# A change to a kernel

A Trainium2 kernel in Tile. Each change is traced through the code before it is run; then its result is given, and at the end why.

## The inputs

From the reference program:

~~~python
D_MODEL = 1024
BATCH = 1
SEQ = 512
DEPTH = 1
ML_HEADS = 4
ML_HEAD_DIM = 128
ML_WIDTH = ML_HEADS * ML_HEAD_DIM
ML_CHUNK = 128
CONV_WIDTH = 4
ATT_Q_HEADS = 8
ATT_KV_HEADS = 2
ATT_HEAD_DIM = 64
ATT_WIDTH = ATT_Q_HEADS * ATT_HEAD_DIM
ATT_KV_WIDTH = ATT_KV_HEADS * ATT_HEAD_DIM
WINDOW = 128
ROPE_THETA = 10000.0
D_MIX = ML_WIDTH + ATT_WIDTH
COL_SIZES = (2 * ML_WIDTH, ML_WIDTH, ML_WIDTH, ML_HEADS, ML_HEADS, ATT_WIDTH, ATT_KV_WIDTH, ATT_KV_WIDTH)
SPLIT_POINTS = tuple(sum(COL_SIZES[:i + 1]) for i in range(len(COL_SIZES) - 1))
D_IN_PROJ = sum(COL_SIZES)
N_GROUPS = 4
EXPERTS_PER_GROUP = 8
N_EXPERTS = N_GROUPS * EXPERTS_PER_GROUP
TOP_K_INNER = 2
D_EXPERT = 256
LN_EPS = 1e-5
ALPHA = (2.0 * DEPTH) ** 0.25
BETA = (8.0 * DEPTH) ** -0.25
kernel_name = "hymba_mlstm_swa_hiermoe_deepnorm"
~~~

The reference program's inputs, by name, type and shape:

~~~text
x: float32 [1, 512, 1024]
w_in: float32 [1, 1024, 2824]
conv_w: float32 [1, 4, 1024]
conv_b: float32 [1, 1024]
mlstm_gate_bias: float32 [1, 2, 4]
mlstm_norm_w: float32 [1, 512]
attn_sinks: float32 [1, 8]
w_out: float32 [1, 1024, 1024]
ln1_w: float32 [1, 1024]
ln1_b: float32 [1, 1024]
w_group_router: float32 [1, 1024, 4]
b_group_router: float32 [1, 4]
w_expert_router: float32 [1, 1024, 32]
b_expert_router: float32 [1, 32]
w_exp_gate: float32 [1, 32, 1024, 256]
w_exp_up: float32 [1, 32, 1024, 256]
w_exp_down: float32 [1, 32, 256, 1024]
ln2_w: float32 [1, 1024]
ln2_b: float32 [1, 1024]
~~~

## The kernel

This version passes the check below. Parts that the changes do not touch are left out, as marked.

~~~python
from itertools import chain
import numpy as np
import concourse.bass as bass
import concourse.tile as tile
from concourse import mybir
from concourse._compat import with_exitstack
from concourse.masks import make_identity
F32 = mybir.dt.float32
F32R = mybir.dt.float32r
BF16 = mybir.dt.bfloat16
F16 = mybir.dt.float16
I32 = mybir.dt.int32
U32 = mybir.dt.uint32
AF = mybir.ActivationFunctionType
OP = mybir.AluOpType
AX = mybir.AxisListType
ENG = mybir.EngineType
T = 512
DM = 1024
NCH = 4
P = 128
DIN = 2824
NE = 32
DE = 256
CAP = 64
NBLK = 48
ALPHA = 2.0 ** 0.25
EPS = 1e-5
BIG = 200000.0
SLOT = 1056
N0, NM, NR, NX = 12, 18, 10, 0
XPAIRS = 1
NV = 2
def ap_of(src, offset, dims):
    return bass.AP(tensor=src.tensor, offset=src.offset + offset, ap=dims)
@with_exitstack
def layer_kernel(ctx, tc, x, w_in, conv_w, conv_b, gate_bias, norm_w, sinks, w_out, ln1_w, ln1_b,
                 w_gr, b_gr, w_er, b_er, w_gate, w_up, w_down, ln2_w, ln2_b, cos_t, sin_t, out,
                 dbg=None):
    nc = tc.nc
    V, A, G, TE, SP = nc.vector, nc.scalar, nc.gpsimd, nc.tensor, nc.sync
    C = ctx.enter_context(tc.tile_pool(name="consts", bufs=1))
    W = ctx.enter_context(tc.tile_pool(name="small", bufs=2))
    PS = ctx.enter_context(tc.tile_pool(name="psum", bufs=1, space=bass.MemoryType.PSUM))
    DR = ctx.enter_context(tc.tile_pool(name="dram", bufs=1, space=bass.MemoryType.DRAM))
    ctx.enter_context(tc.manual_schedule(engines={ENG.SP}))
    pools = {}
    def open_pool(key, n, size, side):
        cm = tc.tile_pool(name=key, bufs=n, side=side, reuse_waits="tile")
        pools[key] = (cm, cm.__enter__(), size)
    def close_pool(key):
        pools.pop(key)[0].__exit__(None, None, None)
    def slot(name, dt=F32, pool="mix"):
        _, p_, n = pools[pool]
        return p_.tile([P, n], dt, tag="s", name=name)
    free = []
    def open_ring(key, n, side):
        open_pool(key, n, DM, side)
        free.extend([key] * n)
    def rslot(name):
        key = free.pop(0)
        return slot(name, pool=key)[:, :DM], key
    open_ring("ring0", N0, "left")
    open_pool("mix", NM, SLOT, "left")
    open_pool("wr", NR, SLOT, "left")
    open_pool("xt", 8, DM, "right")
    def bank(name, n=512, tag="m"):
        return PS.tile([P, n], F32, tag=tag, name=name, bufs={"m": 4, "t": 2, "pj": 2}[tag])
    def show(name, ap):
        if dbg is not None and name in dbg:
            SP.dma_start(dbg[name], ap)
    x2 = x.rearrange("b s d -> (b s) d")
    o2 = out.rearrange("b s d -> (b s) d")
    win = w_in[0]
    yd = DR.tile([2 * T, DM], F32, name="yd")
    COLS = [(2048, 264), (2312, 256), (2568, 256)] + [(256 * i, 256) for i in range(8)]
    raws = {}
    def load_w(i):
        c0, n = COLS[i]
        r = []
        for h in range(2):
            t = slot("wraw", pool="wr")[:, :4 * n].rearrange("p (j n) -> p j n", j=4)
            SP.dma_start(t, ap_of(win, h * 512 * DIN + c0, [[DIN, P], [P * DIN, 4], [1, n]]))
            r.append(t)
        raws[i] = r
    xc = []
    for c in range(NCH):
        t = slot("xc")[:, :DM]
        SP.dma_start(t, x2[c * P:(c + 1) * P])
        xc.append(t)
        if c == 0:
            load_w(0)
    ident = C.tile([P, P], F32, name="ident")
    make_identity(nc, ident)
    def bload(t, src, n):
        G.dma_start(t, ap_of(src, 0, [[0, P], [1, n]]))
        return t
    gbias = bload(C.tile([P, 8], F32, name="gbias"), gate_bias, 8)
    def par(*steps):
        steps = list(steps)
        while steps:
            for g in list(steps):
                if next(g, True):
                    steps.remove(g)
    def split(hi, lo, src, eng=V):
        A.activation(hi, src, AF.Copy)
        eng.tensor_tensor(lo, src, hi, op=OP.subtract)
    def mm3(o, lh, ll, rh, rl, start, stop):
        TE.matmul(o, lh, rh, start=start, stop=False)
        TE.matmul(o, ll, rh, start=False, stop=False)
        TE.matmul(o, lh, rl, start=False, stop=stop)
    def rsqrt(o, v, n):
        G.tensor_scalar(o, v, EPS, None, op0=OP.add)
        G.tensor_tensor(o, o, mhalf[:, 0:n], op=OP.pow)
    def ln_apply(xin, st, w, b, xo):
        mv = W.tile([P, 2], F32, name="lnmv")
        V.bn_aggr(mv, st)
        rs = W.tile([P, 1], F32, name="lnrs")
        rsqrt(rs, mv[:, 1:2], 1)
        for h in range(2):
            hs = slice(h * 512, (h + 1) * 512)
            V.scalar_tensor_tensor(xin[:, hs], xin[:, hs], mv[:, 0:1], w[:, hs], op0=OP.subtract,
                                   op1=OP.mult)
            V.scalar_tensor_tensor(xo[:, hs], xin[:, hs], rs, b[:, hs], op0=OP.mult, op1=OP.add)
    xh = [slot("xh", F32R, "xt").rearrange("p (j n) -> p j n", j=2) for _ in range(4)]
    xl = [slot("xl", F32R, "xt").rearrange("p (j n) -> p j n", j=2) for _ in range(4)]
    def x_t(c):
        for g in range(2):
            p_ = bank("xt", tag="t").rearrange("p (j n) -> p j n", j=4)
            for j in range(4):
                k = g * 4 + j
                TE.transpose(p_[:, j], xc[c][:, k * P:(k + 1) * P], ident)
            for h in range(2):
                q = g * 2 + h
                split(xh[q][:, :, c * P:(c + 1) * P], xl[q][:, :, c * P:(c + 1) * P],
                      p_[:, 2 * h:2 * h + 2])
    ws = {}
    def split_w(i):
        raw = raws.pop(i)
        n = COLS[i][1]
        r = []
        for h in range(2):
            hi = slot("wh", F32R, "wr")[:, :4 * n].rearrange("p (j n) -> p j n", j=4)
            lo = slot("wl", F32R, "wr")[:, :4 * n].rearrange("p (j n) -> p j n", j=4)
            split(hi, lo, raw[h])
            r.append((hi, lo))
        ws[i] = r
    def xs_mm(o, i, c):
        for j in range(8):
            hi, lo = ws[i][j // 4]
            cs = slice(c * P, (c + 1) * P)
            mm3(o, xh[j // 2][:, j % 2, cs], xl[j // 2][:, j % 2, cs], hi[:, j % 4], lo[:, j % 4],
                j == 0, j == 7)
    tq = {}
# ... lines 155 to 157 left out
    gates = C.tile([P, NCH, 8], F32, name="gates")
    def unit_att(i, c):
        n = COLS[i][1]
        off = [0, 264, 520][i]
        p_ = bank("pj", tag="pj")
        xs_mm(p_[:, :n], i, c)
        if i == 0:
            tq[c] = slot("tq")
            V.tensor_add(gates[:, c], p_[:, 0:8], gbias)
            A.copy(tq[c][:, 8:264], p_[:, 8:264])
        elif i == 1:
            A.copy(tq[c][:, off:off + n], p_[:, :n])
        else:
            A.copy(tq[c][:, off:648], p_[:, :648 - off])
            A.copy(av[:, c], p_[:, 648 - off:n])
    qk = [slot("qk")[:, :DM].rearrange("p (j n) -> p j n", j=2) for _ in range(4)]
    def qk_of(m):
        return qk[m // 2][:, m % 2]
    def unit_qk(m):
        i, half = 3 + m // 2, m % 2
        p_ = bank("pj", tag="pj")
        for j in range(8):
            hi, lo = ws[i][j // 4]
            a = hi[:, j % 4, half * P:(half + 1) * P]
            b = lo[:, j % 4, half * P:(half + 1) * P]
            mm3(p_, a, b, xh[j // 2][:, j % 2], xl[j // 2][:, j % 2], j == 0, j == 7)
        cv = slot("conv")
        acc, th = cv[:, 0:T], cv[:, T:2 * T]
        A.activation(acc, p_, AF.Identity, bias=cb[:, m:m + 1], scale=cw[:, 3, m:m + 1])
        for j in range(3):
            s = 3 - j
            V.scalar_tensor_tensor(acc[:, s:], p_[:, :T - s], cw[:, j, m:m + 1], acc[:, s:],
                                   op0=OP.mult, op1=OP.add)
        A.activation(th, acc, AF.Tanh, scale=0.5)
        V.scalar_tensor_tensor(qk_of(m), th, 1.0, acc, op0=OP.add, op1=OP.mult)
    va = [slot("va")[:, :2 * 516].rearrange("p (c h d) -> p c h d", c=2, h=4) for _ in range(2)]
    og = [slot("og")[:, :DM].rearrange("p (c n) -> p c n", c=2) for _ in range(2)]
    for t in va:
        V.memset(t[:, :, :, 128:129], 1.0)
    def unit_v(i, h):
        hf = i - 7
        p_ = bank("pj", tag="pj").rearrange("p (c n) -> p c n", c=2)
        for a in range(2):
            xs_mm(p_[:, a], i, 2 * h + a)
        A.copy(va[h][:, :, 2 * hf:2 * hf + 2, 0:128], p_.rearrange("p c (h d) -> p c h d", h=2))
    def unit_o(i, h):
        hf = i - 9
        hs = slice(hf * 256, (hf + 1) * 256)
        p_ = bank("pj", tag="pj").rearrange("p (c n) -> p c n", c=2)
        for a in range(2):
            xs_mm(p_[:, a], i, 2 * h + a)
        A.activation(og[h][:, :, hs], p_, AF.Tanh, scale=0.5)
        V.scalar_tensor_tensor(og[h][:, :, hs], og[h][:, :, hs], 1.0,
                               nw[:, None, hs].to_broadcast([P, 2, 256]), op0=OP.add, op1=OP.mult)
    kT = slot("kT")[:, :DM].rearrange("p (v n) -> p v n", v=2)
    attT = [slot("attT")[:, :DM].rearrange("p (c g n) -> p c g n", c=2, g=4) for _ in range(2)]
    rq, pr, den = {}, {}, {}
    def rope(c):
        s = slot("rope")
        rq[c] = s
        q4 = tq[c][:, 8:520].rearrange("p (h t d) -> p h t d", h=8, t=2)
        k4 = tq[c][:, 520:648].rearrange("p (h t d) -> p h t d", h=2, t=2)
        o4 = s[:, 0:512].rearrange("p (h t d) -> p h t d", h=8, t=2)
        rt = slot("rtmp")
        u4 = rt[:, 0:512].rearrange("p (h t d) -> p h t d", h=8, t=2)
        cs = cosd[:, c].rearrange("p (t d) -> p t d", t=2)
        sn = sind[:, c].rearrange("p (t d) -> p t d", t=2)
        G.tensor_mul(o4, q4, cs[:, None].to_broadcast([P, 8, 2, 32]))
        for t in range(2):
            G.tensor_mul(u4[:, :, t], q4[:, :, 1 - t], sn[:, None, t].to_broadcast([P, 8, 32]))
        G.tensor_add(o4, o4, u4)
        w4 = rt[:, 512:768].rearrange("p (a v t d) -> p a v t d", a=2, v=2, t=2)
        G.tensor_mul(w4[:, 0], k4, cs[:, None].to_broadcast([P, 2, 2, 32]))
        for t in range(2):
            G.tensor_mul(w4[:, 1, :, t], k4[:, :, 1 - t], sn[:, None, t].to_broadcast([P, 2, 32]))
        kr = s[:, 512:768].rearrange("p (v u d) -> p v u d", v=2, u=2)
        for u in range(2):
            G.tensor_add(kr[:, :, u], w4[:, 0].rearrange("p v t d -> p v (t d)"),
                         w4[:, 1].rearrange("p v t d -> p v (t d)"))
    def att_t(c):
        s = rq[c]
        p_ = bank("qt", tag="t").rearrange("p (j n) -> p j n", j=4)
        for j in range(4):
            TE.transpose(p_[:, j], s[:, j * P:(j + 1) * P], ident)
        A.copy(attT[c // 2][:, c % 2], p_)
        p2 = bank("kt", tag="t").rearrange("p (j n) -> p j n", j=4)
        for v in range(2):
            TE.transpose(p2[:, v], s[:, 512 + v * P:512 + (v + 1) * P], ident)
        A.copy(kT[:, :, c * P:(c + 1) * P], p2[:, 0:2])
    def att_s(c, v):
        if v == 0:
            pr[c] = slot("pr")[:, :DM].rearrange("p (h n) -> p h n", h=8)
            den[c] = W.tile([P, 5, 8], F32, name="den")
# ... lines 251 to 253 left out
        for a in range(2):
            for b in range(2):
                h = 4 * v + 2 * a + b
                rows = slice(64 * b, 64 * b + 64)
                o = pe[b][:, a] if c else pe[b][:, a, 1]
                TE.matmul(o, attT[c // 2][rows, c % 2, h // 2], kT[rows, v, k0:(c + 1) * P], start=True, stop=True)
        smv = sm.rearrange("p (a b) n -> p b a n", b=2)
        for b in range(2):
            if c:
                A.copy(smv[:, b], pe[b][:, :, 0])
            else:
                G.memset(smv[:, b], -1e30)
        for b in range(2):
# ... lines 267 to 282 left out
    def att_p(c, v):
        p_ = bank("pt", tag="t").rearrange("p (h n) -> p h n", h=4)
        for h in range(4):
            TE.transpose(p_[:, h], pr[c][:, 4 * v + h], ident)
        t = slot("pT")[:, :DM].rearrange("p (t h n) -> p t h n", t=2, h=4)
        pT[c, v] = t
        V.tensor_mul(t[:, 1], p_, triu[:, None].to_broadcast([P, 4, P]))
        if c:
            V.tensor_mul(t[:, 0], p_, kprev[:, None].to_broadcast([P, 4, P]))
    def att_o(c):
        p_ = bank("av")
        for t in ((0, 1) if c else (1,)):
            for v in range(2):
                TE.matmul(p_[64 * v:64 * v + 64], av[:, c - 1 + t, 64 * v:64 * v + 64],
                          pT[c, v][:, t].rearrange("p h n -> p (h n)"),
                          start=(t == 0 or c == 0), stop=(t == 1))
        A.copy(attT[c // 2][:, c % 2], p_.rearrange("p (g n) -> p g n", g=4))
    rows = slot("rows")
    lfp = rows[:, 768:896].rearrange("p (c h) -> p c h", c=NCH)
    ip = rows[:, 896:1024].rearrange("p (c h) -> p c h", c=NCH)
    V.memset(lfp, 0.0)
    V.memset(ip, 0.0)
    row = [rows[:, i * P:(i + 1) * P] for i in range(6)]
    mcol = C.tile([P, 4], F32, name="mcol")
    tok = C.tile([P, 4, NCH, 4], F32, name="tok")
    dec = C.tile([P, NCH, 4], F32, name="dec")
    V.memset(mcol, 0.0)
    def gates_lf():
        f = gates[:, :, 4:8]
        u = W.tile([P, NCH, 4], F32, name="glf")
        V.scalar_tensor_tensor(u, f, -1.0, f, op0=OP.mult, op1=OP.min)
        A.activation(u, u, AF.Exp)
        A.activation(u, u, AF.Ln, bias=1.0)
        V.scalar_tensor_tensor(lfp[:, :, 0:4], f, 0.0, u, op0=OP.min, op1=OP.subtract)
        V.tensor_copy(ip[:, :, 0:4], gates[:, :, 0:4])
    def gates_rows():
        l2 = lfp.rearrange("p c h -> p (c h)")
        p_ = bank("gr", tag="t")
# ... lines 321 to 334 left out
        V.tensor_tensor(ab, ab, cm, op=OP.add)
# ... lines 336 to 340 left out
    def gates_tok():
        p_ = bank("gt", tag="t").rearrange("p (q n) -> p q n", q=4)
        for q, r in enumerate((1, 3, 4, 5)):
            TE.transpose(p_[:, q], row[r], ident)
        V.tensor_copy(tok, p_.rearrange("p q (c h) -> p q c h", c=NCH)[:, :, :, 0:4])
        V.tensor_scalar(tok[:, 3], tok[:, 3], 0.25 * 128.0 ** -0.5, None, op0=OP.mult)
        p2 = bank("gd", tag="t")
        TE.matmul(p2[:, 0:P], mcol[:, 2:3].to_broadcast([P, P]), ident, start=True, stop=True)
        V.tensor_copy(dec, p2[:, 0:P].rearrange("p (c h) -> p c h", c=NCH)[:, :, 0:4])
    st = {}
    hml = {}
    def ml_w(c):
        p_ = bank("mw").rearrange("p (h n) -> p h n", h=4)
        TE.matmul(p_, identb, negm[:, None].to_broadcast([P, 4, P]), start=True, stop=False)
        for h in range(4):
            r = 32 * c + h
            TE.matmul(p_[:, h], ident[:, r:r + 1].to_broadcast([P, P]), row[2], start=False, stop=h == 3)
        st[c] = slot("st")[:, :DM].rearrange("p (t h n) -> p t h n", t=2, h=4)
        for h in range(4):
            A.activation(st[c][:, 0, h], p_[:, h], AF.Exp, bias=tok[:, 0, c, h:h + 1])
    def ml_s(c):
        p_ = bank("ms").rearrange("p (h n) -> p h n", h=4)
        cs = slice(c * P, (c + 1) * P)
# ... lines 364 to 373 left out
    def ml_n(c):
        cs = slice(c * P, (c + 1) * P)
# ... lines 376 to 380 left out
        sm = W.tile([P, 4, 4], F32, name="mls")
# ... lines 382 to 401 left out
        bs = W.tile([P, 4, 6], F32, name="mlb")
        mv = W.tile([P, 4, 2], F32, name="mlmv")
# ... lines 404 to 410 left out
    def ml_g(c):
        hc = hml[c // 2][:, c % 2].rearrange("p h d -> p (h d)")
        V.tensor_mul(hc, hc, og[c // 2][:, c % 2])
# ... lines 414 to 427 left out
    def part(e, i):
        src = (w_gate, w_up, w_down)[i // 2][0]
        a = src[e] if isinstance(e, int) else src[bass.ds(e, 1)].rearrange("o k n -> (o k) n")
        a = a.rearrange("(p j) n -> p j n", p=P)
        return a[:, i - 4] if i >= 4 else a[:, 4 * (i % 2):4 * (i % 2) + 4]
    def load_part(e, i):
        t, key = rslot("we")
        keys.append(key)
        if i < 4:
            t = t.rearrange("p (j n) -> p j n", j=4)
        SP.dma_start(t, part(e, i))
        return t
    keys = []
    def release(p, down):
        free.extend(keys[12 * p + 8:12 * p + 12] if down else keys[12 * p:12 * p + 8])
    loads = [(p, i, b) for p in range(16) for i in range(6) for b in range(2)]
    pairs = {p: ([], []) for p in range(16)}
    def prefetch(n):
        while loads and n > 0:
            p, i, b = loads.pop(0)
            pairs[p][b].append(load_part(2 * p + b, i))
            n -= 1
    def load_pair(es):
        r = ([], [])
        for i in range(6):
            for b in range(2):
                r[b].append(load_part(es[b], i))
        return r
    def need(i):
        if i not in raws:
            load_w(i)
        split_w(i)
# ... lines 460 to 467 left out
    identb = C.tile([P, P], BF16, name="identb")
    G.tensor_copy(identb, ident)
    onesb = C.tile([P, P], BF16, name="onesb")
    G.memset(onesb, 1.0)
    def tri(name, mult, op, dt=F32, val=1.0, fill=0.0):
        t = C.tile([P, P], F32, name=name) if dt == F32 else W.tile([P, P], F32, name="trif", bufs=1)
        G.memset(t, val)
        G.affine_select(t, t, pattern=[[mult, P]], compare_op=op, fill=fill, base=0,
                        channel_multiplier=-mult)
        if dt == F32:
            return t
        u = C.tile([P, P], dt, name=name)
        G.tensor_copy(u, t)
        return u
    sink = bload(C.tile([P, 8], F32, name="sink"), sinks, 8)
# ... lines 483 to 487 left out
    cw = C.tile([P, 4, 8], F32, name="cw")
    for j in range(4):
        G.dma_start(cw[:, j], ap_of(conv_w, j * DM, [[1, P], [P, 8]]))
    cb = C.tile([P, 8], F32, name="cb")
# ... lines 492 to 496 left out
    ntriu = C.tile([P, P], F32, name="ntriu")
    G.tensor_scalar(ntriu, triu, -1.0, None, op0=OP.mult)
    kprev = C.tile([P, P], F32, name="kprev")
# ... lines 500 to 502 left out
    rw = C.tile([P, 8, 36], F32, name="rw")
    G.dma_start(rw[:, :, 0:4], ap_of(w_gr, 0, [[4, P], [4 * P, 8], [1, 4]]))
    G.dma_start(rw[:, :, 4:36], ap_of(w_er, 0, [[32, P], [32 * P, 8], [1, 32]]))
    rb = C.tile([P, 36], F32, name="rb")
    G.dma_start(rb[:, 0:4], ap_of(b_gr, 0, [[0, P], [1, 4]]))
    G.dma_start(rb[:, 4:36], ap_of(b_er, 0, [[0, P], [1, 32]]))
    mhalf = C.tile([P, 4], F32, name="mhalf")
    G.memset(mhalf, -0.5)
    iot = C.tile([P, 2 * P], F32, name="iot")
    G.iota(iot, pattern=[[1, 2 * P]], base=0, channel_multiplier=0, allow_small_or_imprecise_dtypes=True)
    iot64 = C.tile([P, 7], F32, name="iot64")
    G.iota(iot64, pattern=[[64, 7]], base=64, channel_multiplier=0, allow_small_or_imprecise_dtypes=True)
    destc = C.tile([P, NCH, 2], F32, name="destc")
    G.iota(destc, pattern=[[P, NCH], [T, 2]], base=1, channel_multiplier=1,
           allow_small_or_imprecise_dtypes=True)
    zt = slot("zt")[:, :DM]
# ... lines 519 to 571 left out
    x1, x1h, x1l, amh, mlm, pys = [], [], [], {}, {}, {}
    def pair_of(d, c, name):
        if c // 2 not in d:
            d[c // 2] = [slot(name, F32R)[:, :DM].rearrange("p (c k n) -> p c k n", c=2, k=4)
                         for _ in range(2)]
        return [t[:, c % 2] for t in d[c // 2]]
    def att_split(c):
        hi, lo = pair_of(amh, c, "ams")
        split(hi, lo, attT[c // 2][:, c % 2])
    def ml_split(c):
        p_ = bank("mt", tag="t").rearrange("p (h n) -> p h n", h=4)
        for h in range(4):
            TE.transpose(p_[:, h], hml[c // 2][:, c % 2, h], ident)
        hi, lo = pair_of(mlm, c, "mls")
        split(hi, lo, p_)
    def out_mm(c, att, halves=(0, 1)):
        hi, lo = pair_of(amh if att else mlm, c, "")
        if att:
            pys[c] = [bank("py", tag="pj" if c == 2 else "m") for _ in range(2)]
        for h in halves:
            hs = slice(h * 512, (h + 1) * 512)
            for k in range(4):
                wh, wl = wos[4 * att + k]
                mm3(pys[c][h], hi[:, k], lo[:, k], wh[:, hs], wl[:, hs], bool(att) and k == 0,
                    not att and k == 3)
    def vec(name, src, t=None):
        t = slot(name)[:, :DM] if t is None else t
        SP.dma_start(t, ap_of(src, 0, [[0, P], [1, DM]]))
        return t
    ohs = C.tile([P, NCH, NE], BF16, name="ohs")
    rsc = slot("rsc")
    oh = rsc[:, 768:1024].rearrange("p (c k e) -> p c k e", c=NCH, k=2)
    rank = C.tile([P, NCH, 2], F32, name="rank")
    idf = C.tile([P, NCH, 2], F32, name="idf")
    cola = C.tile([P, NCH, 2], F32, name="cola")
    cwt = C.tile([P, NCH, 2], F32, name="cwt")
    gl8s = [C.tile([P, 8], F32, name=f"gl8{i}") for i in range(NCH)]
# ... lines 609 to 611 left out
    def norm_a(c, halves=(0, 1)):
        xc_ = x1[c]
        if c not in n1:
            n1[c] = (W.tile([P, 2, 6], F32, name="lnst"), W.tile([P, 4], F32, name="lnmv"))
        s6, mv = n1[c]
        for h in halves:
            hs = slice(h * 512, (h + 1) * 512)
            V.scalar_tensor_tensor(xc_[:, hs], xc_[:, hs], ALPHA, pys[c][h], op0=OP.mult, op1=OP.add)
            V.bn_stats(s6[:, h], xc_[:, hs])
        if 1 in halves:
            V.bn_aggr(mv[:, 0:2], s6)
            rsqrt(mv[:, 2:3], mv[:, 1:2], 1)
# ... lines 624 to 642 left out
    def x1_split(c):
        v = x1[c].rearrange("p (q j) -> p j q", j=8)
        x1h.append(slot("x1h", F32R)[:, :DM].rearrange("p (j q) -> p j q", j=8))
        x1l.append(slot("x1l", F32R)[:, :DM].rearrange("p (j q) -> p j q", j=8))
        split(x1h[c], x1l[c], v, G)
    xts = {}
    def route_t(c):
        xt = slot("x1T")[:, :DM].rearrange("p (j n) -> p j n", j=8)
        xts[c] = xt
        for g in range(2):
            p_ = bank("rt", tag="t").rearrange("p (j n) -> p j n", j=4)
            for j in range(4):
                k = 4 * g + j
                TE.transpose(p_[:, j], x1[c][:, k * P:(k + 1) * P], ident)
            A.copy(xt[:, 4 * g:4 * g + 4], p_)
    pls = {}
    def route_m(c):
        pls[c] = bank("lg")
        for j in range(8):
            TE.matmul(pls[c][:, 0:36], xts[c][:, j], rw[:, j], start=j == 0, stop=j == 7)
    rds = {}
    def route_d(c):
        lg = W.tile([P, 36], F32, name="lg", bufs=4)
# ... lines 666 to 670 left out
        gm = W.tile([P, 8], F32, name="gm", bufs=4)
        gi = W.tile([P, 8], U32, name="gi")
# ... lines 673 to 676 left out
        r = W.tile([P, 12], F32, name="rr", bufs=4)
        V.tensor_copy(r[:, 3:4], gi[:, 0:1])
        yield
        og_ = W.tile([P, 4], F32, name="ohg")
        V.tensor_scalar(og_, iot[:, 0:4], r[:, 3:4], -1e30, op0=OP.not_equal, op1=OP.mult)
        yield
        le = lg[:, 4:36].rearrange("p (g e) -> p g e", g=4)
        V.tensor_add(le, le, og_[:, :, None].to_broadcast([P, 4, 8]))
        yield
        ev = W.tile([P, 8], F32, name="ev", bufs=4)
        ix = W.tile([P, 8], U32, name="ix")
# ... lines 688 to 692 left out
        yield
        V.tensor_tensor(oh[:, c], iot[:, None, 0:NE].to_broadcast([P, 2, NE]),
                        idf[:, c, :, None].to_broadcast([P, 2, NE]), op=OP.is_equal)
        yield
        V.tensor_add(ohs[:, c], oh[:, c, 0], oh[:, c, 1])
        yield
        rds[c] = (r, gm, ev)
    def route_w(c):
        r, gm, ev = rds[c]
        V.tensor_scalar(r[:, 0:1], gm[:, 0:1], -1.0, None, op0=OP.mult)
        yield
        ex = W.tile([P, 4], F32, name="rex")
        A.activation(ex, gl8s[c][:, 0:4], AF.Exp, bias=r[:, 0:1], accum_out=r[:, 1:2])
        V.tensor_sub(r[:, 7:8], ev[:, 1:2], ev[:, 0:1])
        yield
        A.activation(r[:, 8:9], r[:, 7:8], AF.Exp)
        V.reciprocal(r[:, 2:3], r[:, 1:2])
        yield
        V.tensor_scalar(r[:, 9:10], r[:, 8:9], 1.0, None, op0=OP.add)
        yield
        V.reciprocal(r[:, 9:10], r[:, 9:10])
        yield
        V.tensor_mul(cwt[:, c, 0:1], r[:, 9:10], r[:, 2:3])
        yield
        V.tensor_mul(r[:, 10:11], r[:, 8:9], r[:, 9:10])
        yield
        V.tensor_mul(cwt[:, c, 1:2], r[:, 10:11], r[:, 2:3])
        yield
    def route_r(c):
# ... lines 722 to 725 left out
        t2 = W.tile([P, 2, NE], F32, name="rkt")
        V.tensor_mul(t2, oh[:, c], pk[:, None, 0:NE].to_broadcast([P, 2, NE]))
        yield
        V.tensor_reduce(rank[:, c], t2, axis=AX.X, op=OP.add)
        yield
        V.scalar_tensor_tensor(cola[:, c], idf[:, c], float(CAP), rank[:, c], op0=OP.mult, op1=OP.add)
        yield
        u = W.tile([P, 2], F32, name="over")
        V.tensor_scalar(u, rank[:, c], CAP - 0.5, BIG, op0=OP.is_gt, op1=OP.mult)
        yield
        V.tensor_add(cola[:, c], cola[:, c], u)
        yield
    def hot_tiles():
        return (slot("oh")[:, :DM].rearrange("p (c s) -> p c s", c=NCH),
                slot("ohr", F32R)[:, :DM].rearrange("p (c s) -> p c s", c=NCH))
    def hot(ts, c, col):
        V.tensor_scalar(ts[0][:, c], iot, col[:, 0:1], None, op0=OP.is_equal)
        yield
        V.scalar_tensor_tensor(ts[1][:, c], iot, col[:, 1:2], ts[0][:, c], op0=OP.is_equal, op1=OP.add)
        yield
    def pick(p_, j2, o, c, g, n=2):
        for s, w in enumerate((x1h, x1l)):
            TE.matmul(p_[:, j2, 0:P * n], w[c][:, 2 * g + j2], o[:, c, 0:P * n], start=c == 0 and s == 0 and j2 == 0,
                      stop=c == NCH - 1 and s == 1 and j2 == 1)
    def pick_out(xs, p_, g, n=2):
        d = xs[g // 2][:, 2 * (g % 2):2 * (g % 2) + 2, 0:P * n]
        if g % 2:
            V.tensor_copy(d, p_[:, :, 0:P * n])
        else:
            A.copy(d, p_[:, :, 0:P * n])
    def xs_tiles():
        return [slot("xs")[:, :DM].rearrange("p (j n) -> p j n", j=4) for _ in range(2)]
    def hots(p):
        ts, steps = hots_of(p)
        par(steps)
        return ts[1]
    def hots_of(p):
        ts = hot_tiles()
        def steps():
            t = W.tile([P, 8], F32, name="pcol")
            V.tensor_scalar(t, cola.rearrange("p c k -> p (c k)") if p < 16 else q[:, 6], -float(P * p),
                            None, op0=OP.add)
            yield
            for c in range(NCH):
                yield from hot(ts, c, t[:, 2 * c:2 * c + 2])
        return ts, steps()
    def pairs_x(o, n):
        xs = xs_tiles()
        for g in range(4):
            p_ = bank("xp", tag="t").rearrange("p (j n) -> p j n", j=2)
            for j in range(2):
                for c in range(NCH):
                    pick(p_, j, o, c, g, n)
            pick_out(xs, p_, g, n)
        return xs
    oh0 = None
    def first_hot(c):
        nonlocal oh0
        if c == 0:
            oh0 = hot_tiles()
        return hot(oh0, c, cola[:, c])
    xp0 = []
    def first_pick(c):
        if c == 0:
            xp0.extend(bank("xp", tag=t).rearrange("p (j n) -> p j n", j=2) for t in ("pj", "pj", "m", "m"))
        for g in range(4):
            for j in range(2):
                pick(xp0[g], j, oh0[1], c, g)
    NP = 16 + XPAIRS
    def pair_gu(xs, b, wa, wb):
        pg = bank("pg")
        for u in range(2):
            for j in range(8):
                for ab, w in enumerate((wa, wb)):
                    TE.matmul(pg[64 * ab:64 * ab + 64, 256 * u:256 * u + 256],
                              xs[j // 4][:, j % 4, P * b + 64 * ab:P * b + 64 * ab + 64], w[2 * u + j // 4][:, j % 4],
                              start=j == 0, stop=j == 7)
        return pg
    def pair_h(pg, h=None):
        h = slot("hid")[:, 0:DE] if h is None else h
        A.activation(h, pg[:, 0:256], AF.Silu)
        V.tensor_mul(h, h, pg[:, 256:512])
        return h
    def dn_mm(h, wt, ht=None):
        ph = bank("ph", tag="t")[:, 0:256].rearrange("p (j n) -> p j n", j=2)
        hv = h.rearrange("p (q j) -> p j q", j=2)
        for j in range(2):
            TE.transpose(ph[:, j], hv[:, j], ident)
        ht = (slot("ht")[:, 0:256] if ht is None else ht).rearrange("p (j n) -> p j n", j=2)
        V.tensor_copy(ht, ph)
        py = [bank("yo"), bank("yo")]
        for j in range(2):
            for ab in range(2):
                w = wt(ab, 4 + j)
                for u in range(2):
                    TE.matmul(py[u][64 * ab:64 * ab + 64], ht[:, j, 64 * ab:64 * ab + 64],
                              w[:, 512 * u:512 * u + 512], start=j == 0, stop=j == 1)
        return py
    def put(ys, si):
        G.indirect_dma_start(out=yd[:, :], out_offset=bass.IndirectOffsetOnAxis(ap=si, axis=0),
                             in_=ys, in_offset=None, bounds_check=2 * T - 1, oob_is_err=False)
    def scaled(py, cs, ys=None):
        ys = slot("ys")[:, :DM] if ys is None else ys
        A.activation(ys[:, 0:512], py[0], AF.Copy, scale=cs)
        V.tensor_scalar(ys[:, 512:1024], py[1], cs, None, op0=OP.mult)
        return ys
    def finish(py, si, cs, ys=None):
        put(scaled(py, cs, ys), si)
    def held(*w):
        return lambda ab, i: w[ab][i]
    def pair_dn(h, wa, wb, si, cs):
        finish(dn_mm(h, held(wa, wb)), si, cs)
    q = C.tile([P, 7, 8], F32, name="slq")
    rk8 = rank.rearrange("p c k -> p (c k)")
    id8 = idf.rearrange("p c k -> p (c k)")
    idxs = C.tile([P, NBLK // 2], I32, name="idxs")
    eid = C.tile([1, 16], I32, name="eid")
    more = C.tile([1, 2], I32, name="more")
    xcn = C.tile([NE, 10], F32, name="xcn")
    xi = C.tile([P, NE], F32, name="xi")
    xb = C.tile([P, NE], F32, name="xb")
    tv = C.tile([P, 2, NBLK // 2], F32, name="tv")
    cws = C.tile([P, NBLK // 2], F32, name="cws")
    tabs = []
    def slots_a():
        pn = bank("cnt")
        for c in range(NCH):
            TE.matmul(pn[0:NE, 0:1], ohs[:, c], onesb[:, 0:1], start=c == 0, stop=c == NCH - 1)
        V.tensor_copy(xcn[:, 8:9], pn[0:NE, 0:1])
        yield
        V.tensor_scalar(xcn[:, 0:7], iot64[0:NE], xcn[:, 8:9], None, op0=OP.is_lt)
        yield
        V.tensor_reduce(xcn[:, 9:10], xcn[:, 0:7], axis=AX.X, op=OP.add)
        yield
    def slots_b():
        ohr = slot("ohrk")[:, 0:512].rearrange("p (a e) -> p a e", a=8)
        ohb = slot("ohbk")[:, 0:768].rearrange("p (a t e) -> p a t e", a=8, t=2)
        c8 = cwt.rearrange("p c k -> p (c k)")
        tabs.extend((ohr, ohb))
        px = bank("xcum")
        xcb = xcn[:, 9:10].to_broadcast([NE, P])
        TE.matmul(px[:, 0:NE], xcb, triu[0:NE, 0:NE], start=True, stop=True)
        V.tensor_copy(xi, px[:, 0:NE])
        yield
        TE.matmul(px[:, 64:64 + NE], xcb, ident[0:NE, 0:NE], start=True, stop=True)
        V.tensor_sub(xb, xi, px[:, 64:64 + NE])
        yield
        o8 = oh.rearrange("p c k e -> p (c k) e")
        tmp = rsc[:, 0:256].rearrange("p (a e) -> p a e", a=8)
        V.tensor_mul(tmp, o8, xb[:, None].to_broadcast([P, 8, NE]))
        yield
        V.tensor_reduce(q[:, 0], tmp, axis=AX.X, op=OP.add)
        yield
        V.tensor_tensor(tmp[:, :, 0:7], rk8[:, :, None].to_broadcast([P, 8, 7]),
                        iot64[:, None].to_broadcast([P, 8, 7]), op=OP.is_ge)
        yield
        V.tensor_reduce(q[:, 1], tmp[:, :, 0:7], axis=AX.X, op=OP.add)
        yield
        V.scalar_tensor_tensor(q[:, 2], q[:, 1], -64.0, rk8, op0=OP.mult, op1=OP.add)
        yield
        V.scalar_tensor_tensor(q[:, 3], q[:, 1], 31.0, q[:, 0], op0=OP.add, op1=OP.add)
        yield
        V.tensor_sub(q[:, 3], q[:, 3], id8)
        yield
        V.tensor_scalar(q[:, 4], q[:, 1], 0.0, None, op0=OP.is_gt)
        yield
        V.tensor_mul(q[:, 3], q[:, 3], q[:, 4])
        yield
        V.tensor_add(q[:, 3], q[:, 3], id8)
        yield
        V.scalar_tensor_tensor(q[:, 6], q[:, 3], float(CAP), q[:, 2], op0=OP.mult, op1=OP.add)
        yield
        V.tensor_tensor(ohr, iot[:, None, 0:CAP].to_broadcast([P, 8, CAP]),
                        q[:, 2, :, None].to_broadcast([P, 8, CAP]), op=OP.is_equal)
        yield
        d8 = destc.rearrange("p c k -> p (c k)")
        for i in range(8):
            for t, w in enumerate((d8, c8)):
                V.tensor_scalar(ohb[:, i, t], iot[:, 0:NBLK], q[:, 3, i:i + 1], w[:, i:i + 1],
                                op0=OP.is_equal, op1=OP.mult)
                yield
    def slots_c():
        ohr, ohb = tabs
        pt = bank("slot")
        for i in range(8):
            TE.matmul(pt[0:CAP, 0:2 * NBLK], ohr[:, i], ohb[:, i].rearrange("p t e -> p (t e)"),
                      start=i == 0, stop=i == 7)
        pv = pt[0:CAP, 0:2 * NBLK].rearrange("p (t a b) -> p t b a", t=2, b=2)
        for h in range(2):
            V.tensor_copy(tv[64 * h:64 * h + 64, 0], pv[:, 0, h])
            V.tensor_copy(cws[64 * h:64 * h + 64], pv[:, 1, h])
        V.tensor_scalar(tv[:, 1], tv[:, 0], 0.0, BIG, op0=OP.is_equal, op1=OP.mult)
        V.scalar_tensor_tensor(tv[:, 1], tv[:, 0], -1.0, tv[:, 1], op0=OP.add, op1=OP.add)
        V.tensor_copy(idxs, tv[:, 1])
        ecm = rsc[0:1, 256:768].rearrange("p (a e) -> p a e", a=16)
        V.tensor_tensor(ecm, xi[0:1, None].to_broadcast([1, 16, NE]),
                        iot[0:1, 0:16, None].to_broadcast([1, 16, NE]), op=OP.is_le)
        ef = C.tile([1, 20], F32, name="ef")
        V.tensor_reduce(ef[:, 0:16], ecm, axis=AX.X, op=OP.add)
        V.tensor_scalar(eid, ef[:, 0:16], float(NE - 1), None, op0=OP.min)
        V.tensor_scalar(ef[:, 16:17], xi[0:1, NE - 1:NE], 0.5, 0.25, op0=OP.mult, op1=OP.add)
        V.tensor_copy(more[:, 0:1], ef[:, 16:17])
        V.tensor_scalar(more[:, 1:2], xi[0:1, NE - 1:NE], 2.0 * XPAIRS + 0.5, None, op0=OP.is_gt)
    close_pool("xt")
    open_pool("wo", 8, DM, "right")
    for kt in range(4, 8):
        load_wo(kt)
    for kt in range(4):
        load_wo(kt)
    for c in range(NCH):
        att_split(c)
        ml_g(c)
    for c in range(NCH):
        x1.append(slot("x1")[:, :DM])
        G.tensor_copy(x1[c][:, 0:1], attT[1][:, 1, 0, 0:1])
        SP.dma_start(x1[c], x2[c * P:(c + 1) * P])
    l1w, l1b = vec("l1w", ln1_w), vec("l1b", ln1_b)
    free.extend(["mix"] * NX)
    prefetch(NX)
    for h in range(2):
        show(f"att{h}", attT[h].rearrange("p c g n -> p (c g n)"))
        show(f"hml{h}", hml[h].rearrange("p c h d -> p (c h d)"))
    for c in range(3):
        out_mm(c, 1)
    ml_split(0)
    ml_split(1)
    out_mm(0, 0)
    ml_split(2)
    norm_a(0)
    par(norm_b(0))
    out_mm(1, 0)
    ml_split(3)
    out_mm(3, 1)
    norm_a(1)
    par(norm_b(1))
    close_pool("wr")
    open_ring("ring1", NR, "left")
    prefetch(NR)
    xs = xs_tiles()
    with tc.manual_schedule(engines={ENG.PE, ENG.DVE, ENG.Pool}):
# ... lines 966 to 969 left out
        norm_a(2)
        par(norm_b(2), route_d(0))
        route_t(1)
        out_mm(3, 0, (0,))
        x1_split(1)
        route_m(1)
        norm_a(3, (0,))
        par(route_d(1), chain(route_r(0), first_hot(0)))
        out_mm(3, 0, (1,))
        norm_a(3, (1,))
        route_t(2)
        route_m(2)
        par(norm_b(3))
        x1_split(2)
        first_pick(0)
        route_t(3)
        par(route_d(2), chain(route_r(1), first_hot(1)))
        route_m(3)
        x1_split(3)
        par(route_r(2))
        par(route_d(3), first_hot(2))
        first_pick(1)
        first_pick(2)
        par(route_r(3))
        par(first_hot(3))
        first_pick(3)
        for g in range(4):
            pick_out(xs, xp0[g], g)
        par(slots_a())
        pg = pair_gu(xs, 0, *pairs[0])
        hn, steps = hots_of(2)
        hn = hn[1]
        par(slots_b(), *[route_w(c) for c in range(NCH)], steps)
        hs01 = [pair_h(pg)]
        hs01.append(pair_h(pair_gu(xs, 1, *pairs[1])))
        slots_c()
    close_pool("wo")
    open_ring("ring2", 8, "right")
    prefetch(8)
    for n, t in (("idxs", idxs), ("eid", eid), ("cwt", cwt), ("idf", idf), ("rank", rank)):
        show(n, t)
    tok16 = C.tile([P, 4], F32, name="tok16")
    V.tensor_scalar(tok16[:, 0:1], tv[:, 0, 16:17], T + 0.5, -float(T), op0=OP.is_gt, op1=OP.mult)
    V.scalar_tensor_tensor(tok16[:, 0:1], tv[:, 0, 16:17], -1.0, tok16[:, 0:1], op0=OP.add, op1=OP.add)
    V.tensor_scalar(tok16[:, 1:2], tok16[:, 0:1], -2.0 * P, None, op0=OP.add)
    ys01 = [scaled(dn_mm(hs01[p], held(*pairs[p])), cws[:, p:p + 1]) for p in range(2)]
    xs = pairs_x(hn, 2)
    for d in range(2):
        for p in range(2):
            release(p, d > 0)
    prefetch(24)
    hn = hots(4)
    for p in range(2):
        put(ys01[p], idxs[:, p:p + 1])
    prev = None
    for p in range(2, 16):
# ... lines 1026 to 1028 left out
        if p + 2 < 16:
            while loads and free:
                prefetch(1)
        elif p == 14:
            pairs[16] = load_pair([SP.value_load(eid[0:1, k:k + 1], min_val=0, max_val=NE - 1)
                                   for k in range(2)])
        wa, wb = pairs.pop(p)
        h = pair_h(pair_gu(xs, p % 2, wa, wb))
        if p % 2:
            xs = pairs_x(hn, min(2, NP - p - 1))
            if p + 3 < NP:
                hn = hots(p + 3)
        if prev:
            pair_dn(*prev)
# ... lines 1043 to 1046 left out
    def tail_loads(after0=None):
        ya = []
        for c in range(NCH):
            ya.append([rslot("ya")[0] for _ in range(2)])
            for k in range(2):
                SP.dma_start(ya[c][k], yd[k * T + c * P:k * T + (c + 1) * P])
            if c == 0 and after0:
                after0()
        return ya
    def tail(ya):
        xa = []
        for c in range(NCH):
            z = rslot("xa")[0]
            xa.append(z)
            v = z.rearrange("p (q j) -> p j q", j=8)
            G.tensor_add(v, x1h[c].bitcast(F32), x1l[c].bitcast(F32))
            for h in range(2):
                hs = slice(h * 512, (h + 1) * 512)
                p_ = bank("zc")
                for s, t in enumerate((yh, yl)):
                    TE.matmul(p_, oh2[:, c * P:(c + 1) * P], t[:, hs], start=s == 0, stop=s == 1)
                V.scalar_tensor_tensor(z[:, hs], z[:, hs], ALPHA, p_, op0=OP.mult, op1=OP.add)
        for c in range(NCH):
            z = xa[c]
            s6 = W.tile([P, 2, 6], F32, name="lnst")
# ... lines 1072 to 1077 left out
            mv = W.tile([P, 4], F32, name="lnmv")
# ... lines 1079 to 1084 left out
                V.tensor_mul(z[:, hs], z[:, hs], l2[0][:, hs])
                G.tensor_add(z[:, hs], z[:, hs], l2[1][:, hs])
            SP.dma_start(o2[c * P:(c + 1) * P], z)
    l2 = []
    def load_l2():
        l2.extend(vec("l2", w, rslot("l2")[0]) for w in (ln2_w, ln2_b))
    ya = tail_loads(load_l2)
    wa, wb = pairs.pop(16)
    py = dn_mm(pair_h(pair_gu(xs, 0, wa, wb)), held(wa, wb))
    oh2 = slot("oh2", F32R)[:, 0:T]
    for i in range(2):
        V.tensor_scalar(oh2[:, 256 * i:256 * i + 256], iot, tok16[:, i:i + 1], None, op0=OP.is_equal)
    yh, yl = slot("yh", F32R)[:, :DM], slot("yl", F32R)[:, :DM]
    for u in range(2):
        us = slice(512 * u, 512 * u + 512)
        A.activation(yh[:, us], py[u], AF.Copy, scale=cws[:, 16:17])
        V.scalar_tensor_tensor(yl[:, us], py[u], cws[:, 16:17], yh[:, us], op0=OP.mult, op1=OP.subtract)
    tail(ya)
    dcol = C.tile([P, 8], F32, name="dcol")
    def dyn_pair(it):
        ig = W.tile([P, 1], I32, name="dig")
        V.tensor_copy(ig, idxs[:, bass.ds(it + 16, 1)])
        cs = W.tile([P, 1], F32, name="dcs")
        V.tensor_copy(cs, cws[:, bass.ds(it + 16, 1)])
        V.tensor_scalar(dcol, dcol, -float(P), None, op0=OP.add)
        es = [SP.value_load(eid[0:1, bass.ds(it * 2 + i, 1)], min_val=0, max_val=NE - 1)
              for i in range(2)]
        ts = hot_tiles()
        for c in range(NCH):
            par(hot(ts, c, dcol[:, 2 * c:2 * c + 2]))
        xd = pairs_x(ts[1], 1)
        wd = [ts[0].rearrange("p c s -> p (c s)"), slot("wd")[:, :DM]]
        def dload(ab, i):
            w = wd[ab]
            SP.dma_start(w.rearrange("p (j n) -> p j n", j=4) if i < 4 else w, part(es[ab], i))
            return w
        pg = bank("pg")
        for u in range(2):
            for g in range(2):
                for ab in range(2):
                    w = dload(ab, 2 * u + g).rearrange("p (j n) -> p j n", j=4)
                    for j in range(4):
                        TE.matmul(pg[64 * ab:64 * ab + 64, 256 * u:256 * u + 256],
                                  xd[g][:, j, 64 * ab:64 * ab + 64], w[:, j], start=g + j == 0,
                                  stop=g + j == 4)
        t = slot("hdyn")
        h = pair_h(pg, t[:, 0:DE])
        finish(dn_mm(h, dload, t[:, DE:2 * DE]), ig, cs, xd[0].rearrange("p j n -> p (j n)"))
    free.extend(["ring0"] * N0 + ["ring1"] * NR + ["ring2"] * 8)
    nmore = nc.values_load(more[0:1, 1:2], min_val=0, max_val=1)
    with tc.For_i(0, nmore, 1):
        V.tensor_scalar(dcol, q[:, 6], -float(P * (NP - 1)), None, op0=OP.add)
        nx = nc.values_load(more[0:1, 0:1], min_val=0, max_val=8)
        with tc.For_i(XPAIRS, nx, 1) as it:
            dyn_pair(it)
        tail(tail_loads())
    close_pool("ring2")
    close_pool("ring1")
    close_pool("mix")
    close_pool("ring0")
_INS = ["x", "w_in", "conv_w", "conv_b", "mlstm_gate_bias", "mlstm_norm_w", "attn_sinks", "w_out",
        "ln1_w", "ln1_b", "w_group_router", "b_group_router", "w_expert_router", "b_expert_router",
        "w_exp_gate", "w_exp_up", "w_exp_down", "ln2_w", "ln2_b"]
def rope_tables():
    half = 32
    inv = (np.float32(10000.0) ** (-np.arange(half, dtype=np.float32) / np.float32(half))).astype(np.float32)
    ang = np.arange(T, dtype=np.float32)[:, None] * inv[None, :]
    c, s = np.cos(ang).astype(np.float32), np.sin(ang).astype(np.float32)
    return (np.ascontiguousarray(np.concatenate([c, c], 1)),
            np.ascontiguousarray(np.concatenate([-s, s], 1)))
def kernel(**inputs):
# ... lines 1156 to 1161 left out
    for name, a in named:
        arrays[f"in_{name}"] = a
        args.append(nc.dram_tensor(f"in_{name}", a.shape, mybir.dt.from_np(a.dtype),
                                   kind="ExternalInput").ap())
    args.append(nc.dram_tensor("out_0", (1, T, DM), F32, kind="ExternalOutput").ap())
    with tile.TileContext(nc) as tc:
        layer_kernel(tc, *args)
    r = run_bass_kernel_spmd(nc, [arrays], core_ids=[0])
    return r.results[0]["out_0"]
~~~

## The check

Each version is built for the chip and then run in the instruction-level simulator with its race detector on. The run must end, and the outputs must be finite and agree with the reference within bounds. A version can fail by a data race, a semaphore race, a deadlock, NaN or inf, wrong values, a read of memory that it has not written, or a refusal by the build. The simulator fills memory that was never written with NaN and refuses most reads of bytes that still belong to an earlier tile. Tile gives a tile its slot at its first write; tiles of one tag take their slots in the order in which the code first writes them, while other ready work may be reordered; a deadlock over slots is found when the kernel is built.

## Change 1, to the kernel above

~~~diff
--- before.py
+++ after.py
@@ -28,7 +28,8 @@
 EPS = 1e-5
 BIG = 200000.0
 SLOT = 1056
-N0, NM, NR, NX = 12, 18, 10, 0
+N0, NM, NF, NR = 10, 13, 6, 10
+FRONT = {"xc", "rows", "kT", "zt", "conv", "og", "st", "x1", "rsc"}
 XPAIRS = 1
 NV = 2
 def ap_of(src, offset, dims):
@@ -50,8 +51,8 @@
         pools[key] = (cm, cm.__enter__(), size)
     def close_pool(key):
         pools.pop(key)[0].__exit__(None, None, None)
-    def slot(name, dt=F32, pool="mix"):
-        _, p_, n = pools[pool]
+    def slot(name, dt=F32, pool=None):
+        _, p_, n = pools[pool or ("front" if name in FRONT else "mix")]
         return p_.tile([P, n], dt, tag="s", name=name)
     free = []
     def open_ring(key, n, side):
@@ -63,6 +64,7 @@
     open_ring("ring0", N0, "left")
     open_pool("mix", NM, SLOT, "left")
     open_pool("wr", NR, SLOT, "left")
+    open_pool("front", NF, SLOT, "right")
     open_pool("xt", 8, DM, "right")
     def bank(name, n=512, tag="m"):
         return PS.tile([P, n], F32, tag=tag, name=name, bufs={"m": 4, "t": 2, "pj": 2}[tag])
@@ -170,11 +172,13 @@
         else:
             A.copy(tq[c][:, off:648], p_[:, :648 - off])
             A.copy(av[:, c], p_[:, 648 - off:n])
-    qk = [slot("qk")[:, :DM].rearrange("p (j n) -> p j n", j=2) for _ in range(4)]
+    qk = []
     def qk_of(m):
         return qk[m // 2][:, m % 2]
     def unit_qk(m):
         i, half = 3 + m // 2, m % 2
+        if not half:
+            qk.append(slot("qk")[:, :DM].rearrange("p (j n) -> p j n", j=2))
         p_ = bank("pj", tag="pj")
         for j in range(8):
             hi, lo = ws[i][j // 4]
@@ -190,18 +194,20 @@
                                    op0=OP.mult, op1=OP.add)
         A.activation(th, acc, AF.Tanh, scale=0.5)
         V.scalar_tensor_tensor(qk_of(m), th, 1.0, acc, op0=OP.add, op1=OP.mult)
-    va = [slot("va")[:, :2 * 516].rearrange("p (c h d) -> p c h d", c=2, h=4) for _ in range(2)]
-    og = [slot("og")[:, :DM].rearrange("p (c n) -> p c n", c=2) for _ in range(2)]
-    for t in va:
-        V.memset(t[:, :, :, 128:129], 1.0)
+    va, og = [], []
     def unit_v(i, h):
         hf = i - 7
+        if not hf:
+            va.append(slot("va")[:, :2 * 516].rearrange("p (c h d) -> p c h d", c=2, h=4))
+            V.memset(va[h][:, :, :, 128:129], 1.0)
         p_ = bank("pj", tag="pj").rearrange("p (c n) -> p c n", c=2)
         for a in range(2):
             xs_mm(p_[:, a], i, 2 * h + a)
         A.copy(va[h][:, :, 2 * hf:2 * hf + 2, 0:128], p_.rearrange("p c (h d) -> p c h d", h=2))
     def unit_o(i, h):
         hf = i - 9
+        if not hf:
+            og.append(slot("og")[:, :DM].rearrange("p (c n) -> p c n", c=2))
         hs = slice(hf * 256, (hf + 1) * 256)
         p_ = bank("pj", tag="pj").rearrange("p (c n) -> p c n", c=2)
         for a in range(2):
@@ -210,7 +216,7 @@
         V.scalar_tensor_tensor(og[h][:, :, hs], og[h][:, :, hs], 1.0,
                                nw[:, None, hs].to_broadcast([P, 2, 256]), op0=OP.add, op1=OP.mult)
     kT = slot("kT")[:, :DM].rearrange("p (v n) -> p v n", v=2)
-    attT = [slot("attT")[:, :DM].rearrange("p (c g n) -> p c g n", c=2, g=4) for _ in range(2)]
+    attT = []
     rq, pr, den = {}, {}, {}
     def rope(c):
         s = slot("rope")
@@ -236,6 +242,8 @@
                          w4[:, 1].rearrange("p v t d -> p v (t d)"))
     def att_t(c):
         s = rq[c]
+        if c % 2 == 0:
+            attT.append(slot("attT")[:, :DM].rearrange("p (c g n) -> p c g n", c=2, g=4))
         p_ = bank("qt", tag="t").rearrange("p (j n) -> p j n", j=4)
         for j in range(4):
             TE.transpose(p_[:, j], s[:, j * P:(j + 1) * P], ident)
@@ -736,12 +744,11 @@
         V.tensor_add(cola[:, c], cola[:, c], u)
         yield
     def hot_tiles():
-        return (slot("oh")[:, :DM].rearrange("p (c s) -> p c s", c=NCH),
-                slot("ohr", F32R)[:, :DM].rearrange("p (c s) -> p c s", c=NCH))
-    def hot(ts, c, col):
-        V.tensor_scalar(ts[0][:, c], iot, col[:, 0:1], None, op0=OP.is_equal)
-        yield
-        V.scalar_tensor_tensor(ts[1][:, c], iot, col[:, 1:2], ts[0][:, c], op0=OP.is_equal, op1=OP.add)
+        return slot("ohr", F32R)[:, :DM].rearrange("p (c s) -> p c s", c=NCH)
+    def hot(o, c, col):
+        V.tensor_scalar(o[:, c], iot, col[:, 0:1], None, op0=OP.is_equal)
+        yield
+        V.scalar_tensor_tensor(o[:, c], iot, col[:, 1:2], o[:, c].bitcast(F32), op0=OP.is_equal, op1=OP.add)
         yield
     def pick(p_, j2, o, c, g, n=2):
         for s, w in enumerate((x1h, x1l)):
@@ -756,9 +763,9 @@
     def xs_tiles():
         return [slot("xs")[:, :DM].rearrange("p (j n) -> p j n", j=4) for _ in range(2)]
     def hots(p):
-        ts, steps = hots_of(p)
+        o, steps = hots_of(p)
         par(steps)
-        return ts[1]
+        return o
     def hots_of(p):
         ts = hot_tiles()
         def steps():
@@ -790,7 +797,7 @@
             xp0.extend(bank("xp", tag=t).rearrange("p (j n) -> p j n", j=2) for t in ("pj", "pj", "m", "m"))
         for g in range(4):
             for j in range(2):
-                pick(xp0[g], j, oh0[1], c, g)
+                pick(xp0[g], j, oh0, c, g)
     NP = 16 + XPAIRS
     def pair_gu(xs, b, wa, wb):
         pg = bank("pg")
@@ -801,17 +808,17 @@
                               xs[j // 4][:, j % 4, P * b + 64 * ab:P * b + 64 * ab + 64], w[2 * u + j // 4][:, j % 4],
                               start=j == 0, stop=j == 7)
         return pg
-    def pair_h(pg, h=None):
-        h = slot("hid")[:, 0:DE] if h is None else h
+    def pair_h(pg):
+        h = W.tile([P, DE], F32, name="hid")
         A.activation(h, pg[:, 0:256], AF.Silu)
         V.tensor_mul(h, h, pg[:, 256:512])
         return h
-    def dn_mm(h, wt, ht=None):
+    def dn_mm(h, wt):
         ph = bank("ph", tag="t")[:, 0:256].rearrange("p (j n) -> p j n", j=2)
         hv = h.rearrange("p (q j) -> p j q", j=2)
         for j in range(2):
             TE.transpose(ph[:, j], hv[:, j], ident)
-        ht = (slot("ht")[:, 0:256] if ht is None else ht).rearrange("p (j n) -> p j n", j=2)
+        ht = W.tile([P, DE], F32, name="ht").rearrange("p (j n) -> p j n", j=2)
         V.tensor_copy(ht, ph)
         py = [bank("yo"), bank("yo")]
         for j in range(2):
@@ -940,8 +947,6 @@
         G.tensor_copy(x1[c][:, 0:1], attT[1][:, 1, 0, 0:1])
         SP.dma_start(x1[c], x2[c * P:(c + 1) * P])
     l1w, l1b = vec("l1w", ln1_w), vec("l1b", ln1_b)
-    free.extend(["mix"] * NX)
-    prefetch(NX)
     for h in range(2):
         show(f"att{h}", attT[h].rearrange("p c g n -> p (c g n)"))
         show(f"hml{h}", hml[h].rearrange("p c h d -> p (c h d)"))
@@ -998,14 +1003,14 @@
         par(slots_a())
         pg = pair_gu(xs, 0, *pairs[0])
         hn, steps = hots_of(2)
-        hn = hn[1]
         par(slots_b(), *[route_w(c) for c in range(NCH)], steps)
         hs01 = [pair_h(pg)]
         hs01.append(pair_h(pair_gu(xs, 1, *pairs[1])))
         slots_c()
     close_pool("wo")
-    open_ring("ring2", 8, "right")
-    prefetch(8)
+    close_pool("front")
+    open_ring("ring2", 8 + NF, "right")
+    prefetch(8 + NF)
     for n, t in (("idxs", idxs), ("eid", eid), ("cwt", cwt), ("idf", idf), ("rank", rank)):
         show(n, t)
     tok16 = C.tile([P, 4], F32, name="tok16")
@@ -1109,11 +1114,11 @@
         V.tensor_scalar(dcol, dcol, -float(P), None, op0=OP.add)
         es = [SP.value_load(eid[0:1, bass.ds(it * 2 + i, 1)], min_val=0, max_val=NE - 1)
               for i in range(2)]
-        ts = hot_tiles()
+        o = hot_tiles()
         for c in range(NCH):
-            par(hot(ts, c, dcol[:, 2 * c:2 * c + 2]))
-        xd = pairs_x(ts[1], 1)
-        wd = [ts[0].rearrange("p c s -> p (c s)"), slot("wd")[:, :DM]]
+            par(hot(o, c, dcol[:, 2 * c:2 * c + 2]))
+        xd = pairs_x(o, 1)
+        wd = [slot("wd")[:, :DM] for _ in range(2)]
         def dload(ab, i):
             w = wd[ab]
             SP.dma_start(w.rearrange("p (j n) -> p j n", j=4) if i < 4 else w, part(es[ab], i))
@@ -1127,10 +1132,8 @@
                         TE.matmul(pg[64 * ab:64 * ab + 64, 256 * u:256 * u + 256],
                                   xd[g][:, j, 64 * ab:64 * ab + 64], w[:, j], start=g + j == 0,
                                   stop=g + j == 4)
-        t = slot("hdyn")
-        h = pair_h(pg, t[:, 0:DE])
-        finish(dn_mm(h, dload, t[:, DE:2 * DE]), ig, cs, xd[0].rearrange("p j n -> p (j n)"))
-    free.extend(["ring0"] * N0 + ["ring1"] * NR + ["ring2"] * 8)
+        finish(dn_mm(pair_h(pg), dload), ig, cs, xd[0].rearrange("p j n -> p (j n)"))
+    free.extend(["ring0"] * N0 + ["ring1"] * NR + ["ring2"] * (8 + NF))
     nmore = nc.values_load(more[0:1, 1:2], min_val=0, max_val=1)
     with tc.For_i(0, nmore, 1):
         V.tensor_scalar(dcol, q[:, 6], -float(P * (NP - 1)), None, op0=OP.add)
~~~

### Trace

1. Hunks in order.
 - Constants: `N0` 12→10, `NM` 18→13, new `NF = 6`, `FRONT` name set, `NX` gone.
 - `slot` sends FRONT names to pool "front", all others to "mix"; "front" opens on the right, below "xt".
 - `qk`, `va`, `og`, `attT` are allocated inside their units.
 - `hot_tiles`/`hot` use one F32R tile in place; `hots`, `hots_of`, `first_pick` and `hn` follow.
 - `pair_h` and `dn_mm` take `hid` and `ht` from `W` (2 buffers each).
 - The `NX` prefetch is removed; "front" closes after "wo"; `ring2` has 14 slots.
 - `dyn_pair`: one `o`, two `wd` slots, no `hdyn`; the `free` list is adjusted.

2. Pool nesting. Right side: front, xt; `close_pool("xt")`, open wo, `close_pool("wo")`, `close_pool("front")`, open ring2. This is last-in first-out. Left side: ring0, mix, wr, then ring1 in place of wr. Closed.

3. Space. Before: 12·4096 + 28·4224 + 8·4096 = 200192 bytes per partition. After: 10·4096 + 29·4224 + 8·4096 = 196224. `W` gains 2·1024 for `hid` and 2·1024 for `ht`, so the net growth is 128 bytes. ring2 needs 14·4096 = 57344 against 58112 for front plus xt. The constants are partly unseen, so the total cannot be formed; growth is small.

4. The lists built on demand. `qk.append` runs at even `m`, `og.append` at `i == 9`, `va.append` at `i == 7`, `attT.append` at even `c`. Each needs ascending calls for its index to match. The driver calls are in the left-out lines 519 to 571, so nothing is claimed there. The ones memset of `va` still precedes the copies of columns 0:128 and covers column 128 of every head.

5. In-place `hot`. The first op writes `o[:, c]` as F32R with 0 or 1. The second reads `o[:, c].bitcast(F32)` and writes the same elements at the same addresses. The values are exact and every column c is written before `pick`. Is the read after write on one engine safe? The Trainium skill's VectorE page says a pipeline drain alone does not make such a read safe, and a semaphore does; Tile tracks this dependency on the tile and emits it. Closed.

6. `hid` and `ht` in `W`. `hs01` holds two `hid` tiles, and two buffers exist. In the loop, `h` of pair p is written while `prev` holds pair p−1; `pair_dn(*prev)` then reads the older one before pair p+1 writes a third. Two suffice. `ht` is consumed inside `dn_mm`.

7. Front count. At the start there are four `xc` and `rows`; `zt` makes six. Later `og` 2, `kT`, `rows`, `conv` and `st` share the six, in an order partly hidden. At the end there are four `x1` and `rsc`, five in all. `x1` is read by routing only inside the section that ends before `close_pool("front")`. `rsc` is last read in `slots_c`, also before it. The printed lines show no fault.

8. Mix count in the routing section. `x1h` and `x1l` give 8 tiles that live on. At `x1_split(3)`: 8, `oh0` and one `x1T` make 10. At `pick_out`: 8 + 1 + `xs` 2 = 11. At `slots_b`: 8 + `xs` 2 + `hn` 1 + `ohrk` + `ohbk` = 13, exactly `NM`. After `slots_c`, `ys01` 2 + `hn` 1 + new `xs` 2 + 8 = 13 again. The pair after it needs a new `hn`, which takes the old one's slot once `pairs_x` has read it. It fits with nothing spare.

9. Middle pairs. At p = 3: 8 + `xs` 2 + `hn` 1, then one `ys`: 12. Old `xs` are dead once `pair_gu` of the odd pair has read them. Closed.

10. Mix count at the tail. `oh2 = slot("oh2", F32R)[:, 0:T]` and `yh, yl = slot("yh", F32R)..., slot("yl", F32R)...` name no FRONT entry, so three more mix slots are taken. Who reads them last? `tail` uses `oh2[:, c * P:(c + 1) * P]` and `(yh, yl)`, and `G.tensor_add(v, x1h[c].bitcast(F32), x1l[c].bitcast(F32))`. `tail` is called twice: `tail(ya)`, and `tail(tail_loads())` inside `with tc.For_i(0, nmore, 1)`, after the inner loop with `dyn_pair(it)`. So 8 + 3 = 11 mix tiles stay live across `dyn_pair`, and two slots remain of 13.

11. `dyn_pair` on two free slots. `o` takes one, making 12. `pairs_x(o, 1)` writes `xd[0]` at g = 0, making 13. `xd[1]` is first written at g = 2. Is it stuck there? The "t" tag has two PSUM buffers: while g = 2's copy waits, g = 3's picks can run into the other bank, since g = 1's bank empties into `xd[0]`. These are the last reads of `o`, so `o` can be released and `xd[1]` can take its slot. The count is then 11 + 2 = 13. This point alone is not fatal if the builder counts the peak.

12. Next, `wd = [slot("wd")[:, :DM] for _ in range(2)]`. `dload(0, 0)` is the first write of `wd[0]`, into mix, and needs a fourteenth slot. What could be released? `xd[0]` and `xd[1]` are read by the `TE.matmul(pg[...], xd[g][...], w[:, j], ...)` calls, whose `w` is `wd`; `xd[0]` is also the destination of `finish(...)`, later still. `x1h`, `x1l`, `oh2`, `yh` and `yl` are read by the second `tail`, which is after the loop. So the `wd[0]` load waits for a slot whose release needs matmuls that wait for that load.

13. Check against the passing code: 18 slots, 11 held, `ts` 2, `xd` 2, `wd` 1, `hdyn` 1 gives 17. That fitted. The change needs 11 + 2 + 2 = 15 even after `o` is freed, against 13. `hid` and `ht` moving to `W` removed one tile, while the pool lost five.

14. Does the cycle depend on `nmore` being 1? No: slots are assigned when the body is built, and the body is traced whatever its trip count. The rings do not help either, since `slot("wd")` does not use `rslot`.

15. Weighing. The count in step 12 is certain on any schedule and is met at build time, so no run is needed. Hidden lines could only add mix tiles or fault earlier; step 8 has no slack, and a mix shortage there would be a slot deadlock as well. The 128 bytes of growth and the list order in step 4 are the lesser risks. The forecast is a slot deadlock in "mix", found at build, at `wd` in `dyn_pair`.

Verdict before the run: it deadlocks (chance of passing: 4 in 100).

### Result

The version deadlocked.

~~~text
DeadlockException: Deadlock detected!
Tile ohr_5196 (needed by I-5161, BassTileLoopBlock from kernel.py::1141) is waiting for a slot of tag 's' of pool 'mix' (bufs=13); only 11 of that tag's slots are held (by oh2_4994, x1h_2494, x1h_2555, x1h_2646, x1h_2723, x1l_2495, x1l_2556, x1l_2647, x1l_2724, yh_4997, yl_4998), but this control-flow block can't start until as many are free as its body uses.
If the tiles on a line above must be live at the same time, raise bufs= for their tag or give some of them another tag.
  line 1170, in kernel: with tile.TileContext(nc) as tc:
~~~

## Trying a fix

Steps 10 and 12 found it: eight `x1h`/`x1l`, `oh2`, `yh` and `yl` are the 11 held of 13, leaving two, while `dyn_pair` takes five mix tiles. The message blocks loop block I-5161, naming `ohr_5196`, before `wd`. The body's mix demand must be two.

~~~diff
--- before.py
+++ after.py
@@ -1115,9 +1115,9 @@
         es = [SP.value_load(eid[0:1, bass.ds(it * 2 + i, 1)], min_val=0, max_val=NE - 1)
               for i in range(2)]
-        o = hot_tiles()
+        o = slot("ohr", F32R, free.pop(0))[:, :DM].rearrange("p (c s) -> p c s", c=NCH)
         for c in range(NCH):
             par(hot(o, c, dcol[:, 2 * c:2 * c + 2]))
         xd = pairs_x(o, 1)
-        wd = [slot("wd")[:, :DM] for _ in range(2)]
+        wd = [rslot("wd")[0] for _ in range(2)]
         def dload(ab, i):
             w = wd[ab]
@@ -1134,5 +1134,5 @@
                                   stop=g + j == 4)
         finish(dn_mm(pair_h(pg), dload), ig, cs, xd[0].rearrange("p j n -> p (j n)"))
-    free.extend(["ring0"] * N0 + ["ring1"] * NR + ["ring2"] * (8 + NF))
+    free[:] = ["ring0"] * (N0 - 2) + ["ring1"] * (NR - 2) + ["ring2"] * (6 + NF)
     nmore = nc.values_load(more[0:1, 1:2], min_val=0, max_val=1)
     with tc.For_i(0, nmore, 1):
~~~

Only the two `xs` tiles remain in mix, so 11 + 2 = 13. The rings serve `ohr`, two `wd`, eight `ya` and four `xa`: 15 entries, eight from ring0 and seven from ring1. Each ring keeps two slots back for the live `l2` tiles, wherever they lie. No pool grows. The remaining risk is a second fault hidden behind this one, such as a space shortage or an order in the left-out driver. Chance of passing: 80 in 100.

The patched version passed the check.

The pass confirms that two mix tiles in the body fit beside the 11 held; it was not run on a chip. The patch cures the fault for the check and keeps the change; the rewritten `free` list, not tested alone, leaves two slots of each ring out. "The body's mix demand must be two" is too strict: at most two, with 11 held. Moving `oh2`, `yh` and `yl` off mix would leave eight held and five slots for the five tiles of the body; this was not run.

## Why change 1 failed

By the message's rule, a control-flow block cannot start until as many slots of a tag are free as its body uses. Tiles that `tail(tail_loads())` reads after the inner loop cannot be released for it. Before the change, 18 mix slots less those tiles left seven, and the body took six: `oh`, `ohr`, two `xs`, `wd` and `hdyn`.

On a chip. The build stops while the instructions are being ordered, so no program exists and nothing reaches a chip.

The trace in hindsight. The forecast was right. Step 10 decided it: 8 + 3 = 11 tiles stay live across `dyn_pair` and two slots remain. Step 13's 17 against 18 and at least 15 against 13 recount correctly.

Step 11 is false in "`o` takes one, making 12": the block never starts, so `ohr` gets nothing although two slots are free. Its "This point alone is not fatal" stays open: `ohr` and the two `xs` alone would fit two slots if the builder counts the peak, and not if it counts the sum. The patched version, with only the two `xs` in mix, does not settle which. Step 12 is false in "the `wd[0]` load waits for a slot": the message has `ohr` waiting at the loop block. Step 15 repeats it with "at `wd` in `dyn_pair`".

"mix" did not run out at the points that steps 8 and 9 counted. Steps 3, 4 and 7 left parts to unprinted lines; the patched version, which leaves the pool sizes, the list order and the front pool as the change made them, passed.

To carry over. When a pool shared with a dynamic Tile loop is shrunk, add the slots held by tiles written before the loop and still read in or after it to the slots of that tag that the tiles first written in its body use, because by the message the whole block waits until that many are free. The number used is not simply the number of tiles the body names: `dyn_pair` in the passing kernel names five banks of tag "t", which has two buffers.
